# A change to a kernel

A Trainium2 kernel in raw Bass. Each change is traced through the code before it is run; then its result is given, and at the end why.

## The inputs

From the reference program:

~~~python
D_MODEL = 2048
BATCH = 1
SEQ = 256
DEPTH = 1
N_META = 16
BLOCK = 128
PAD = BLOCK - N_META
ATT_WIDTH = D_MODEL // 2
ATT_HEAD_DIM = 64
ATT_Q_HEADS = ATT_WIDTH // ATT_HEAD_DIM
ATT_KV_HEADS = 2
ATT_GROUP = ATT_Q_HEADS // ATT_KV_HEADS
ATT_KV_WIDTH = ATT_KV_HEADS * ATT_HEAD_DIM
WINDOW = 128
ROPE_THETA = 10000.0
RET_WIDTH = D_MODEL - ATT_WIDTH
RET_HEAD_DIM = 256
RET_HEADS = RET_WIDTH // RET_HEAD_DIM
MIX_WIDTH = ATT_WIDTH + RET_WIDTH
SPLITS = [ATT_WIDTH,
          ATT_WIDTH + ATT_KV_WIDTH,
          ATT_WIDTH + 2 * ATT_KV_WIDTH,
          ATT_WIDTH + 2 * ATT_KV_WIDTH + RET_WIDTH,
          ATT_WIDTH + 2 * ATT_KV_WIDTH + 2 * RET_WIDTH,
          ATT_WIDTH + 2 * ATT_KV_WIDTH + 3 * RET_WIDTH]
IN_COLS = ATT_WIDTH + 2 * ATT_KV_WIDTH + 4 * RET_WIDTH
PEER_HEADS = 8
PEER_N_KEYS = 128
PEER_N_EXPERTS = PEER_N_KEYS * PEER_N_KEYS
PEER_D_KEY = 256
PEER_HALF = PEER_D_KEY // 2
PEER_TOPK = 16
PEER_TOKEN_BLOCK = 128
LN_EPS = 1e-5
def setup_inputs(seed: int = 0) -> dict:
    key = jax.random.key(seed)
    ks = jax.random.split(key, 16)
    nrm = lambda k, shape: jax.random.normal(k, shape, jnp.float32)
    x = nrm(ks[0], (BATCH, SEQ, D_MODEL))
    meta_tokens = nrm(ks[1], (N_META, D_MODEL))
    ln_in_g = 1.0 + 0.02 * nrm(ks[2], (D_MODEL,))
    ln_in_b = 0.02 * nrm(ks[3], (D_MODEL,))
    beta = DEEPNORM_BETA
    col_scale = jnp.concatenate([
        jnp.ones((ATT_WIDTH + ATT_KV_WIDTH,), jnp.float32),
        jnp.full((ATT_KV_WIDTH,), beta, jnp.float32),
        jnp.ones((2 * RET_WIDTH,), jnp.float32),
        jnp.full((RET_WIDTH,), beta, jnp.float32),
        jnp.ones((RET_WIDTH,), jnp.float32)])
    w_in = nrm(ks[4], (DEPTH, D_MODEL, IN_COLS)) * (D_MODEL ** -0.5) * col_scale
    att_sinks = 0.5 * nrm(ks[5], (DEPTH, ATT_Q_HEADS))
    w_out = nrm(ks[6], (DEPTH, MIX_WIDTH, D_MODEL)) * (MIX_WIDTH ** -0.5) * beta
    ln_mix_g = 1.0 + 0.02 * nrm(ks[7], (DEPTH, D_MODEL))
    ln_mix_b = 0.02 * nrm(ks[8], (DEPTH, D_MODEL))
    peer_wq = nrm(ks[9], (DEPTH, D_MODEL, PEER_HEADS * PEER_D_KEY)) * (D_MODEL ** -0.5)
    peer_subkeys = nrm(ks[10], (DEPTH, PEER_HEADS, 2, PEER_N_KEYS, PEER_HALF)) * (PEER_HALF ** -0.5)
    peer_u = nrm(ks[11], (DEPTH, PEER_N_EXPERTS, D_MODEL)) * (D_MODEL ** -0.5)
    peer_v = nrm(ks[12], (DEPTH, PEER_N_EXPERTS, D_MODEL)) * beta
    ln_ffn_g = 1.0 + 0.02 * nrm(ks[13], (DEPTH, D_MODEL))
    ln_ffn_b = 0.02 * nrm(ks[14], (DEPTH, D_MODEL))
    return {"x": x, "meta_tokens": meta_tokens, "ln_in_g": ln_in_g, "ln_in_b": ln_in_b,
            "w_in": w_in, "att_sinks": att_sinks, "w_out": w_out,
            "ln_mix_g": ln_mix_g, "ln_mix_b": ln_mix_b,
            "peer_wq": peer_wq, "peer_subkeys": peer_subkeys, "peer_u": peer_u, "peer_v": peer_v,
            "ln_ffn_g": ln_ffn_g, "ln_ffn_b": ln_ffn_b}
def setup_inputs(seed=0):
    import zlib
    import numpy as np
    out = dict(_drawn_inputs(seed))
    spreads = {}
    factors = {'att_sinks': 8.0, 'ln_ffn_g': 2.779, 'ln_ffn_b': 2.788}
    for name, (base, spread) in spreads.items():
        noise = np.random.default_rng([zlib.crc32(name.encode()), seed]).standard_normal(out[name].shape)
        drawn = base * np.exp(spread * noise) if base else spread * noise
        out[name] = __import__('jax').numpy.asarray(drawn.astype(out[name].dtype))
    for name, factor in factors.items():
        out[name] = (out[name] * factor).astype(out[name].dtype)
    return out
~~~

## The kernel

This version passes the check below. Parts that the changes do not touch are left out, as marked.

~~~python
import math
from contextlib import ExitStack
import concourse.bass as bass
from concourse import mybir
F32 = mybir.dt.float32
F32R = mybir.dt.float32r
U32 = mybir.dt.uint32
ALU = mybir.AluOpType
ACT = mybir.ActivationFunctionType
AX = mybir.AxisListType
P = 128
D = 2048
KC = D // P
META = 16
TILES = 2
TOK = TILES * P
KEYS = META + TOK
GCOLS = 512
QK = 2
LOADS = KC // QK
LATE = 3 * LOADS // 4
NRAW, NSPLIT = 4, 6
STAGES = 3
AQ_HEADS, AHD = 16, 64
RET_HEADS, RHD = 4, 256
COL_AK = AQ_HEADS * AHD
COL_RET = COL_AK + 4 * AHD
LN_EPS = 1e-5
ALPHA = 2.0 ** 0.25
NEG = -1e30
NORM_TILES = (TILES, 1, TILES, TILES)
PH, TOPK, NKEY = 8, 16, 128
PICKS = PH * TOPK
PARTS = PH
SLOTS = (8, 4)
OCT = 8
TURNS = TOPK // OCT
GROUP = 4
PAIR = GROUP // 2
BANKS = 4
GRID_BANKS = 2
ROUNDS = P // (BANKS * GROUP)
FILLS = BANKS * 2
POOL_FILLS = (3, 7)
HOT_SLOTS = 3
V_RAW, V_SPLIT = 4, 2
C_ROPE_A = 0
C_ROPE_R = C_ROPE_A + 3 * 64
C_MASK = C_ROPE_R + 3 * 256
C_DECAY = C_MASK + 144 + 256
C_END = C_DECAY + RET_HEADS * 2 * TOK
def projection_groups():
    groups = [("aq", 0, 512, (0, 1)), ("aq", 512, 512, (0, 1)), ("akv", COL_AK, 256, (0, 1, 2))]
    width = RET_HEADS * RHD
    for pair in range(2):
        for n, kind in enumerate(("rq", "rk", "rv", "rg")):
            groups.append((kind, COL_RET + n * width + pair * 512, 512,
                           (0, 1) if kind in ("rq", "rg") else (0, 1, 2)))
    return groups
GROUPS = projection_groups()
def schedule():
    turn = lambda g: [("turn", g, b) for b in GROUPS[g][3]]
    rope = lambda g: [("rope", g, b) for b in GROUPS[g][3]]
    copy = lambda g: [("copy", g, b) for b in GROUPS[g][3]]
    att = [(g, t) for g in range(2) for t in range(TILES)]
    s = [("ln", "in"), ("proj", 0), ("ln", "meta")] + turn(0) + [("proj", 1)] + rope(0) + turn(1)
    s += [("proj", 2)] + rope(1) + turn(2) + copy(2) + [("proj", 3)] + rope(2) + turn(3)
    s += [("proj", 4)] + rope(3) + turn(4) + [("attS", *att[0])]
    s += [("proj", 5)] + copy(5) + rope(4) + [("attO", *att[0]), ("attS", *att[1])]
    s += [("proj", 6)] + copy(6) + [("retS", 0), ("attO", *att[1]), ("attS", *att[2]), ("retO", 0)]
    s += [("proj", 7)] + turn(7) + [("retS", 1), ("attO", *att[2]), ("retT", 0), ("attS", *att[3]), ("retO", 1)]
    s += [("proj", 8)] + rope(7) + turn(8) + [("attO", *att[3]), ("retT", 1)]
    s += [("proj", 9)] + rope(8) + copy(9) + [("retS", 2)]
    s += [("proj", 10)] + copy(10) + [("retO", 2)]
    s += [("out", 0, 0, 2), ("retS", 3), ("retT", 2), ("out", 0, 2, 4), ("retO", 3), ("out", 0, 4, LATE)]
    s += [("retT", 3), ("out", 0, LATE, LOADS)]
# ... lines 77 to 85 left out
SCHED = schedule()
class Plan:
    def __init__(self):
# ... lines 89 to 99 left out
        def tile(key, engines):
            self.unit[key] = len(self.readers)
            self.readers.append(tuple(engines))
        for job in SCHED:
# ... lines 104 to 130 left out
            if kind == "rope":
                self.stage[job] = self.stage[("turn", *job[1:])] = len(self.stage_t)
                self.stage_t.append(self.t[job][0])
        self.freed = []
# ... lines 135 to 140 left out
PLAN = Plan()
def build(nc, x, meta, ln_in_g, ln_in_b, w_in, sinks, w_out, ln_mix_g, ln_mix_b, wq, subkeys,
          peer_u, peer_v, ln_ffn_g, ln_ffn_b, consts, ident_c, iota_c, out):
    with ExitStack() as ctx:
        sem = lambda name: ctx.enter_context(nc.semaphore(name))
        def at(name, shape, offset, dt=F32):
            return nc.alloc_sbuf_tensor_at(name, [P] + shape, dt, offset=offset)
        small = lambda name, shape, dt=F32: ctx.enter_context(nc.sbuf_tensor(name, [P] + shape, dt))
        ident = small("ident", [P])
        iota = small("iota", [P])
        stats = small("stats", [TILES, 4, 6])
        mv = small("mv", [TILES, 2])
        rstd = small("rstd", [2, TILES])
        ids = small("ids", [TILES, PICKS], U32)
        gates = small("gates", [TILES, PICKS])
        sink = small("sink", [AQ_HEADS])
        mx = small("mx", [4, 8])
        gn = small("gn", [2, TILES])
        gsum = small("gsum", [2, PH])
        lot = [small(f"lot{i}", [3, BANKS * GROUP]) for i in range(2)]
        idq = small("idq", [2, OCT], U32)
        KB = 1024
        r_stream = -(-nc.sbuf_base // 32) * 32
        r_hT = r_stream + 4 * (4 * TOK + 4 * KEYS + 5 * GCOLS)
        r_work = r_hT + 4 * KC * KEYS
        r_qT = r_work + 8 * KB
        r_rest = r_qT + 8 * KB
        r_hT_lo = r_rest
        r_mix = r_hT_lo + 4 * KC * KEYS
        r_raw = r_mix + 32 * KB
        r_split = r_raw + NRAW * QK * 4 * GCOLS
        r_tab = r_split + NSPLIT * 2 * QK * 4 * GCOLS
# ... lines 173 to 180 left out
        mixT = at("mixT", [KC, TOK], r_mix, F32R)
        mixT_lo = at("mixT_lo", [KC, TOK], r_mix + 16 * KB, F32R)
        w_raw = at("w_raw", [NRAW, QK, GCOLS], r_raw)
        w_hi = at("w_hi", [NSPLIT, QK, GCOLS], r_split, F32R)
# ... lines 185 to 191 left out
        pqT = at("pqT", [2 * PH, TOK], r_mix)
        skT = at("skT", [2 * PH, NKEY], r_mix + 16 * KB)
        subn = at("subn", [4, P], r_mix + 24 * KB)
        work = at("work", [8 * TOK], r_work)
        prob = work[:, :].rearrange("p (h k) -> p h k", h=8)
        qT = at("qT", [8, TOK], r_qT)
        stage = at("stage", [STAGES, GCOLS], r_misc)
        pT = at("pT", [2, 4, P], r_misc + 6 * KB)
        kT = at("kT", [2, KEYS], r_misc + 10 * KB)
        av = at("av", [3, P], r_misc + 10 * KB + 8 * KEYS)
        sT = at("sT", [5 * P], r_misc + 10 * KB + 8 * KEYS + 12 * P)
        gated = at("gated", [TILES, RHD], r_misc + 10 * KB + 8 * KEYS + 32 * P)
        r_tail = r_rest + 4 * NKEY * TOK
        grid = at("grid", [NKEY, TOK], r_rest)
        U = [at(f"U{i}", [D], r) for i, r in enumerate((r_tail, r_tail + 8 * KB, r_hT, r_hT + 8 * KB)
                                                      + (r_rest, r_rest + 8 * KB, r_raw + 16 * KB, r_raw + 24 * KB))]
        hot = [[at(f"hot{e}{i}", [2, PAIR, P], r + 2 * KB * i) for i in range(n)]
               for e, n, r in ((0, 2, r_tail + 16 * KB), (1, HOT_SLOTS, r_tail + 8 * KB))]
        turned = at("turned", [3, P], r_tail + 20 * KB)
        square = at("square", [2, 256], r_tail + 22 * KB)
        alphaI = at("alphaI", [P], r_tail + 20 * KB + 12 * P)
        halves = at("halves", [TILES, 2, PICKS], r_stream + 16 * KB)
        dots = at("dots", [TILES * PICKS], r_hT + 16 * KB)
        v_raw = [at(f"v_raw{i}", [D], r) for i, r in enumerate((r_work, r_qT, r_tail, r_tail + 8 * KB))]
        v_hi = [at(f"v_hi{i}", [D], r, F32R) for i, r in enumerate((r_hT, r_stream))]
        v_lo = [at(f"v_lo{i}", [D], r + 8 * KB, F32R) for i, r in enumerate((r_hT, r_stream))]
        g_hi = at("g_hi", [V_SPLIT, TOK], r_tail + 16 * KB, F32R)
        g_lo = at("g_lo", [V_SPLIT, TOK], r_tail + 18 * KB, F32R)
        gb_last = at("gb_last", [2, D], r_rest)
        result = at("result", [TILES, D], r_rest + 16 * KB)
        h_saved = nc.dram_tensor("h_saved", (TOK, D), F32, kind="Internal").ap()
        def psum(name, dt=F32):
            return ctx.enter_context(nc.psum_tensor(name, [P, 512], dt))
# ... lines 225 to 231 left out
        hi_done = sem("hi_done")
        lo_done = {"pool": sem("lo_done_pool"), "dve": sem("lo_done_dve")}
        w_used = sem("w_used")
        saved, back = sem("saved"), sem("back")
        tables_in = sem("tables_in")
        pj_full = sem("pj_full")
        pj_read = {"dve": sem("pj_read_dve"), "act": sem("pj_read_act")}
        t_full, t_hi = sem("t_full"), sem("t_hi")
        t_read = {"dve": sem("t_read_dve"), "act": sem("t_read_act")}
        d_full, d_read = sem("d_full"), sem("d_read")
        stage_full = sem("stage_full")
        dve_step = sem("dve_step")
        act_step = sem("act_step")
        norm_var, norm_sd = sem("norm_var"), sem("norm_sd")
        ln_part, ln_done = sem("ln_part"), sem("ln_done")
        soft_max, soft_exp, soft_prob = sem("soft_max"), sem("soft_exp"), sem("soft_prob")
        ret_gated = sem("ret_gated")
        gate_ready, keys_taken = sem("gate_ready"), sem("keys_taken")
        gvar, gsd = sem("gvar"), sem("gsd")
        picks_ready = sem("picks_ready")
        fexp_in, fexp_out = sem("fexp_in"), sem("fexp_out")
        def rope_tab(kind, b, n):
            half = AHD // 2 if kind[0] == "a" else RHD // 2
            o = (C_ROPE_A if kind[0] == "a" else C_ROPE_R) + b * 2 * half
            return consts_sb[0:n, o:o + half], consts_sb[0:n, o + half:o + 2 * half]
# ... lines 257 to 264 left out
        loads += [(src, g * GCOLS, GCOLS, q) for src in (w_out, wq) for g in range(4) for q in range(LOADS)]
        first_out = len(GROUPS) * LOADS
        first_wq = first_out + 4 * LOADS
        last_unit = [PLAN.unit[("proj", g, GROUPS[g][3][-1])] for g in range(len(GROUPS))]
        last_unit += [PLAN.unit[(kind, g, b)] for kind, b in (("out", 1), ("pq", 3)) for g in range(4)]
        def wait_used(eng, n):
            group, q = divmod(n, LOADS)
            if q == LOADS - 1:
                eng.wait_ge(pj_full, last_unit[group] + 1)
            else:
                eng.wait_ge(w_used, group * (LOADS - 1) + q + 1)
        def lo_by(n):
            return "dve" if n >= first_out + 2 * LOADS - 2 else "pool"
        def wait_split(eng, n):
            eng.wait_ge(lo_done[lo_by(n)], sum(lo_by(m) == lo_by(n) for m in range(n + 1)))
        def split_rest(eng, n):
            cols = loads[n][2]
            eng.tensor_tensor(w_lo[:, n % NSPLIT, :, 0:cols], w_raw[:, n % NRAW, :, 0:cols],
                              w_hi[:, n % NSPLIT, :, 0:cols].bitcast(F32), ALU.subtract).then_inc(lo_done[lo_by(n)], 1)
        def wait_t_read(eng, t):
            last, count = PLAN.t_read[t]
            eng.wait_ge(t_read[last], count)
        sub_in_q = [sem(f"sub_in{i}") for i in range(4)]
        u_in = [sem(f"u_in{i}") for i in range(SLOTS[0])]
        u_free = sem("u_free")
        ids_staged = sem("ids_staged")
        slot_seen = sem("slot_seen")
        lot_taken = [sem(f"lot_taken{i}") for i in range(2)]
        gelus, weights, weights_t, turned_ready = sem("gelus"), sem("weights"), sem("weights_t"), sem("turned_ready")
        hot_full, hot_used = [sem(f"hot_full{i}") for i in range(2)], sem("hot_used")
        grid_read = sem("grid_read")
        alpha_ready, seeded = sem("alpha_ready"), sem("seeded")
        v_in = [sem(f"v_in{i}") for i in range(V_RAW)]
        g_rounded = sem("g_rounded")
        v_added = sem("v_added")
        v_rounded, v_split, v_used = sem("v_rounded"), sem("v_split"), sem("v_used")
        out_done = sem("out_done")
        acc = [tb + db, pj]
        by_key = lambda n: qT[:, n, :].rearrange("p (m k) -> p m k", m=16)
        sv, si, sif = by_key(0), by_key(1).bitcast(U32), by_key(2)
        fv = qT[:, 3, 0:PICKS].rearrange("p (m k) -> p m k", m=8)
        fi = qT[:, 3, PICKS:].bitcast(U32).rearrange("p (m k) -> p m k", m=8)
        by_half = lambda n: qT[:, n, :].rearrange("p (s m k) -> p s m k", s=2, m=8)
# ... lines 308 to 310 left out
        def _(sp):
# ... lines 312 to 316 left out
            sp.dma_start(xm, meta).then_inc(x_in[2], 16)
            sp.dma_start(iota[:, :], iota_c).then_inc(consts_in, 16)
            sp.dma_start(sink[:, :], sinks.partition_broadcast(P)).then_inc(consts_in, 16)
            for n, (src, c0, cols, q) in enumerate(loads):
                if n >= NRAW:
                    wait_split(sp, n - NRAW)
# ... lines 323 to 346 left out
            def load_chunk(c, k):
                sp.dma_start(v_raw[k][:, :], peer_v[bass.ts(c, P), :]).then_inc(v_in[k], 16)
            for k in range(V_RAW):
                if k == 0:
# ... lines 351 to 353 left out
                if k == 3:
                    sp.wait_ge(hot_used, 2 + TILES * ROUNDS * FILLS)
                load_chunk(k, k)
            for first, end in ((1, 16), (16, NKEY // V_RAW)):
# ... lines 358 to 372 left out
        def _(pe):
            def unit_bank(u):
                if u >= 4:
                    for e, n in PLAN.freed[u - 4].items():
                        pe.wait_ge(pj_read[e], n)
                return pj[u % 4]
            def t_bank(t):
                if t >= 2:
                    wait_t_read(pe, t - 2)
                return tb[t % 2]
            def d_bank(d):
                if d >= 2:
                    pe.wait_ge(d_read, d - 1)
                return db[d % 2]
            def product(units, group, q0, q1, lhs, rows_of, cols, ready=None):
                for q in range(q0, q1):
                    n = group * LOADS + q
# ... lines 390 to 406 left out
            for job in SCHED:
# ... lines 408 to 467 left out
                    def pv(pair):
                        wait_t_read(pe, PLAN.t[job][pair])
                        for e in range(2):
                            o = out_bank[64 * e:64 * e + 64, pair * P:(pair + 1) * P]
                            nc.tensor.matmul(o, av[0:n0, 2 if tile == 0 else 0, 64 * g:64 * g + 64],
                                             pT[0:n0, pair % 2, 2 * e, :], start=True, stop=False)
                            last = nc.tensor.matmul(o, av[:, tile, 64 * g:64 * g + 64],
                                                    pT[:, pair % 2, 2 * e + 1, :], start=False, stop=True)
                        return last
# ... lines 477 to 510 left out
                elif kind == "retO":
# ... lines 512 to 520 left out
                    nc.tensor.matmul(bank[:, RHD:2 * RHD], sT[:, 2 * P:3 * P], v(1), start=False,
                                     stop=True).then_inc(d_full, 1)
                elif kind == "retT":
                    hd = job[1]
# ... lines 525 to 578 left out
            for e in ("act", "dve"):
                pe.wait_ge(t_read[e], max(n for last, n in PLAN.t_read if last == e))
            pe.wait_ge(d_read, sum(map(len, PLAN.d.values())))
            pe.wait_ge(pj_read["act"], PLAN.freed[-1]["act"])
            def seed(tile, c):
                return nc.tensor.matmul(acc[tile][c][:, :], alphaI[:, :], h[:, tile, c * 512:(c + 1) * 512],
                                        start=True, stop=False, skip_group_check=True)
            for tile in range(TILES):
                if tile == 1:
# ... lines 588 to 590 left out
                bank = acc[0][1]
                for s_, src in enumerate((halves[:, tile, 0, :], halves[:, tile, 1, :],
                                          dots[:, tile * PICKS:(tile + 1) * PICKS])):
                    last = nc.tensor.transpose(bank[:, s_ * P:(s_ + 1) * P], src, ident[:, :])
                last.then_inc(weights_t, 1)
                if tile == 1:
                    for c in range(GRID_BANKS, 4):
                        seed(1, c)
                    pe.wait_ge(turned_ready, TILES)
                    seed(0, 1)
                with pe.Fori(0, ROUNDS) as i:
                    r = i + tile * ROUNDS
                    for b in range(BANKS):
                        pe.wait_ge(grid_read, r * BANKS + b + 1)
                        bank = pj[b % GRID_BANKS]
                        for f in range(2):
                            g = 2 * b + f
                            if tile == 0:
                                pe.wait_ge(hot_full[0], i * FILLS + g + 1)
                                src = hot[0][f]
                            elif g in POOL_FILLS:
                                m = POOL_FILLS.index(g)
                                pe.wait_ge(hot_full[0], i * len(POOL_FILLS) + (ROUNDS * FILLS + m + 1))
                                src = hot[0][m]
                            else:
                                m = sum(x not in POOL_FILLS for x in range(g))
                                pe.wait_ge(hot_full[1], i * (FILLS - len(POOL_FILLS)) + m + 1)
                                src = hot[1][m % HOT_SLOTS]
                            for j in range(PAIR):
                                o = (PAIR * f + j) * P
                                last = nc.tensor.matmul(bank[:, o:o + P], src[:, 1, j, :], src[:, 0, j, :],
                                                        start=True, stop=True)
                            last.then_inc(hot_used, 1)
            pe.wait_ge(grid_read, GRID_BANKS + TILES * ROUNDS * BANKS)
            for c in range(GRID_BANKS):
                last = seed(1, c)
            last.then_inc(seeded, 1)
            def chunk(c, k):
                pe.wait_ge(v_split, c + 1)
                for tile in range(TILES):
                    cols = slice(tile * P, (tile + 1) * P)
                    for n in range(4):
                        d = slice(n * 512, (n + 1) * 512)
                        for g, v in ((g_hi, v_hi), (g_hi, v_lo), (g_lo, v_hi)):
                            last = nc.tensor.matmul(acc[tile][n][:, :], g[:, k, cols], v[k][:, d],
                                                    start=False, stop=False, skip_group_check=True)
                    last.then_inc(v_added if tile == 0 else v_used, 1)
            with pe.Fori(0, NKEY // V_SPLIT) as i:
# ... lines 639 to 641 left out
        def _(act):
            steps = [0]
            def link(ins):
                steps[0] += 1
                ins.then_inc(act_step, 1)
                act.wait_ge(act_step, steps[0])
            def norm_sqrt(n):
                act.wait_ge(norm_var, n + 1)
                sd = rstd[:, 0, 0:NORM_TILES[n]]
                nc.scalar.activation(sd, sd, ACT.Sqrt).then_inc(norm_sd, 1)
            def gate_exp(tile):
                act.wait_ge(fexp_in, (tile + 1) * PARTS)
                nc.scalar.activation(gates[:, tile, :], gates[:, tile, :], ACT.Exp).then_inc(fexp_out, 1)
            rounded = [0]
            def round_weights(until):
                for n in range(rounded[0], min(until, len(loads))):
                    act.wait_ge(raw_in[n % NRAW], 16 * (n // NRAW + 1))
                    if n >= NSPLIT:
                        wait_used(act, n - NSPLIT)
                    cols = loads[n][2]
                    nc.scalar.copy(w_hi[:, n % NSPLIT, :, 0:cols], w_raw[:, n % NRAW, :, 0:cols]).then_inc(hi_done, 1)
                    rounded[0] = n + 1
            for job in SCHED:
# ... lines 665 to 689 left out
                elif kind == "rope":
# ... lines 691 to 702 left out
                    dst = {"aq": lambda: qT[:, 4 * g:4 * g + 4, b * P:(b + 1) * P],
                           "akv": lambda: kT[:, :, k0:k1],
                           "rq": lambda: rqT[:, :, b * P:(b + 1) * P],
                           "rk": lambda: rkT[:, :, k0:k1]}[gk]()
                    nc.scalar.copy(dst, src).then_inc(t_read["act"], 1)
                elif kind == "copy":
                    _, g, b = job
# ... lines 710 to 716 left out
                    if GROUPS[g][0] == "akv":
                        act.wait_ge(pj_read["dve"], PLAN.freed[u]["dve"])
                        nc.scalar.copy(av[0:n, b, :], pj[u % 4][0:n, P:2 * P]).then_inc(pj_read["act"], 1)
                    elif GROUPS[g][0] == "rv":
                        nc.scalar.copy(rv[0:n, b, :], pj[u % 4][0:n, :]).then_inc(pj_read["act"], 1)
                    else:
                        nc.scalar.activation(rg[:, b, :], pj[u % 4][:, :], ACT.Silu).then_inc(pj_read["act"], 1)
# ... lines 724 to 731 left out
                elif kind == "attO":
                    _, g, tile = job
                    n0 = META if tile == 0 else P
                    for pair, t in enumerate(PLAN.t[job]):
# ... lines 736 to 738 left out
                        if tile == 0:
                            nc.scalar.copy(dst[0:META, :, 0, :], src[0:META, :, 0, :])
                            nc.scalar.copy(dst[:, :, 1, :], src[:, :, 1, :]).then_inc(t_read["act"], 1)
                        else:
                            nc.scalar.copy(dst, src).then_inc(t_read["act"], 1)
                elif kind == "retO":
                    act.wait_ge(gvar, job[1] + 1)
                    nc.scalar.activation(gn[:, 1, :], gn[:, 1, :], ACT.Sqrt).then_inc(gsd, 1)
                elif kind == "retT":
# ... lines 748 to 750 left out
                    c0 = 8 + 2 * hd
                    nc.scalar.copy(mixT[:, c0:c0 + 2, :].rearrange("p c (t n) -> p t c n", t=2),
                                   tb[t % 2][:, :].rearrange("p (t c n) -> p t c n", t=2, c=2)).then_inc(t_hi, 1)
                elif kind == "subT":
                    t = PLAN.t[job][0]
                    act.wait_ge(t_full, t + 1)
                    nc.scalar.copy(skT[:, 4 * job[1]:4 * job[1] + 4, :],
                                   tb[t % 2][:, :].rearrange("p (c n) -> p c n", c=4)).then_inc(t_read["act"], 1)
                elif kind == "pq":
                    for b in range(4):
                        u = PLAN.unit[("pq", job[1], b)]
                        act.wait_ge(pj_full, u + 1)
                        nc.scalar.copy(pqT[:, 4 * job[1] + b, :], pj[u % 4][:, 0:TOK]).then_inc(pj_read["act"], 1)
                elif kind == "ps":
                    _, tile, b = job
                    if (tile, b) == (1, 0):
                        act.wait_ge(keys_taken, PARTS)
                    u = PLAN.unit[job]
                    act.wait_ge(pj_full, u + 1)
                    nc.scalar.copy(work[:, b * 512:(b + 1) * 512], pj[u % 4][:, :]).then_inc(pj_read["act"], 1)
            def turn_over(tile):
                act.wait_ge(u_free, SLOTS[0] + (tile + 1) * PICKS)
                d = dots[:, tile * PICKS:(tile + 1) * PICKS]
                nc.scalar.activation(d, d, ACT.Gelu).then_inc(gelus, 1)
                act.wait_ge(weights_t, tile + 1)
                nc.scalar.copy(turned[:, :, :], acc[0][1][:, 0:3 * P].rearrange("p (s t) -> p s t", s=3)
                               ).then_inc(turned_ready, 1)
            def copy_grids(r, tile, first):
                for b in range(BANKS):
                    act.wait_ge(hot_used, 2 + r * FILLS + 2 * b + 2)
                    nc.scalar.copy(grid[:, :, bass.ds(first + b * GROUP, GROUP)].rearrange("p a t -> p t a"),
                                   pj[b % GRID_BANKS][:, :].rearrange("p (t a) -> p t a", t=GROUP)).then_inc(grid_read, 1)
            gate_exp(0)
            turn_over(0)
            for r in range(ROUNDS):
                if r == ROUNDS - 2:
                    gate_exp(1)
                copy_grids(r, 0, r * BANKS * GROUP)
            def round_rows(k, loaded, used=None):
                act.wait_ge(v_in[k], loaded * 16)
                if used is not None:
                    act.wait_ge(v_used, used)
                nc.scalar.copy(v_hi[k % V_SPLIT][:, :], v_raw[k][:, :]).then_inc(v_rounded, 1)
            def round_grid(c, k):
                nc.scalar.copy(g_hi[:, k % V_SPLIT, :], grid[:, bass.ds(c, 1), :].rearrange("p a t -> p (a t)")
                               ).then_inc(g_rounded, 1)
            turn_over(1)
            round_rows(0, 1)
            with act.Fori(0, ROUNDS) as i:
                copy_grids(i + ROUNDS, 1, i * (BANKS * GROUP) + P)
            act.wait_ge(grid_read, GRID_BANKS + TILES * ROUNDS * BANKS)
            round_grid(0, 0)
            for k in range(1, V_RAW):
                if k == 1:
                    act.wait_ge(seeded, 1)
                round_rows(k, 1, k - 1 if k >= V_SPLIT else None)
                round_grid(k, k)
            with act.Fori(1, NKEY // V_RAW) as i:
                for k in range(V_RAW):
                    round_rows(k, i + 1, i * V_RAW + (k - 1))
                    round_grid(i * V_RAW + k, k)
            norm_sqrt(3)
        dve_steps = [0]
        def link(ins):
            dve_steps[0] += 1
            ins.then_inc(dve_step, 1)
            nc.vector.wait_ge(dve_step, dve_steps[0])
        def take_lot(eng, lot_, taken, r, i):
            eng.tensor_copy(lot_[:, :, :], turned[:, :, bass.ts(i, BANKS * GROUP)]).then_inc(taken, 1)
            eng.wait_ge(taken, r + 1)
        def fill_hot(eng, lot_, rows_, f, tokens, done):
            for j in tokens:
                one = lambda s: lot_[:, s, f * PAIR + j:f * PAIR + j + 1]
                eng.tensor_scalar(rows_[:, 0, j, :], iota[:, :], one(0), None, ALU.is_equal)
                last = eng.tensor_scalar(rows_[:, 1, j, :], iota[:, :], one(1), one(2), ALU.is_equal, ALU.mult)
            if tokens[-1] == PAIR - 1:
                last.then_inc(done, 1)
        def norm_rows(number, n=P):
            tiles = slice(0, NORM_TILES[number])
            for tile in range(NORM_TILES[number]):
                last = nc.vector.bn_aggr(mv[0:n, tile, :], stats[0:n, tile, :, :].rearrange("p a b -> p (a b)"))
            link(last)
            if n < P:
                link(nc.vector.memset(rstd[:, 0, tiles], 1.0))
            nc.vector.tensor_scalar_add(rstd[0:n, 0, tiles], mv[0:n, tiles, 1], LN_EPS).then_inc(norm_var, 1)
            nc.vector.wait_ge(norm_sd, number + 1)
            link(nc.vector.reciprocal(rstd[0:n, 1, tiles], rstd[0:n, 0, tiles]))
        def norm_columns(parts, gain_bias, done):
            for dst, src, n, tile, cols in parts:
                last = nc.vector.scalar_tensor_tensor(out=dst, in0=src, scalar=mv[0:n, tile, 0:1],
                                                      in1=gain_bias[0:n, 0, cols], op0=ALU.subtract, op1=ALU.mult)
            link(last)
            for dst, src, n, tile, cols in parts:
                nc.vector.scalar_tensor_tensor(out=dst, in0=dst, scalar=rstd[0:n, 1, tile:tile + 1],
                                               in1=gain_bias[0:n, 1, cols], op0=ALU.mult, op1=ALU.add).then_inc(done, 1)
        @block.vector
        def _(dve):
            def best_keys(tile, part):
# ... lines 849 to 852 left out
                def step(f):
                    for s, m in enumerate(ms):
                        last = f(s, m)
                    link(last)
                step(lambda s, m: nc.vector.max(sv[:, m, 0:8], s3[:, m, :]))
                step(lambda s, m: nc.vector.max_index(si[:, m, 0:8], sv[:, m, 0:8], s3[:, m, :]))
                step(lambda s, m: nc.vector.match_replace(rest[s], sv[:, m, 0:8], s3[:, m, :], -3e38))
                step(lambda s, m: nc.vector.max(sv[:, m, 8:16], rest[s]))
                step(lambda s, m: nc.vector.max_index(si[:, m, 8:16], sv[:, m, 8:16], rest[s]))
                both = slice(2 * part, 2 * part + 2)
                nc.vector.tensor_copy(sif[:, both, :], si[:, both, :]).then_inc(keys_taken, 1)
            def picks(tile, part):
                dve.wait_ge(keys_taken, tile * PARTS + part + 1)
# ... lines 866 to 893 left out
            def norm_gates(tile):
                dve.wait_ge(fexp_out, tile + 1)
                gv = by_pick(gates[:, tile, :])
                link(nc.vector.reduce_sum(gsum[:, 0, :], gv, AX.X))
                link(nc.vector.reciprocal(gsum[:, 1, :], gsum[:, 0, :]))
                link(nc.vector.tensor_tensor(gv, gv, gsum[:, 1, :].unsqueeze(2).to_broadcast([P, PH, TOPK]), ALU.mult))
            def rope(src, dst, heads, half, cos, sin, n, twice):
                r = lambda a: a[0:n, 0:heads * 2 * half].rearrange("p (a s c) -> p a s c", a=heads, s=2)
                bc = lambda tab: tab.unsqueeze(1).unsqueeze(1).to_broadcast([n, heads, 2, half])
                a, b = r(ropeA), r(ropeB)
                s4 = src.rearrange("p (a s c) -> p a s c", a=heads, s=2)
                nc.vector.tensor_tensor(a, s4, bc(cos), ALU.mult)
                ins = nc.vector.tensor_tensor(b, s4, bc(sin), ALU.mult)
                ins.then_inc(pj_read["dve"], 1)
                return a, b
            def ln_rest(t, part, src):
                dve.wait_ge(t_hi, PLAN.t_split[t] + 1)
                nc.vector.tensor_tensor(hT_lo[part], src, hT[part].bitcast(F32), ALU.subtract).then_inc(t_read["dve"], 1)
            split = [0]
            def split_weights(until):
                for n in range(split[0], min(until, len(loads))):
                    if lo_by(n) == "dve":
                        dve.wait_ge(hi_done, n + 1)
                        split_rest(nc.vector, n)
                    split[0] = n + 1
            for job in SCHED:
# ... lines 920 to 940 left out
                    def rests(q):
                        for tile in range(TILES):
                            t = PLAN.t[job][TILES * q + tile]
                            part = (slice(None), slice(4 * q, 4 * q + 4), slice(*spots[tile]))
                            ln_rest(t, part, tb[t % 2][:, :].rearrange("p (k n) -> p k n", k=4))
# ... lines 946 to 995 left out
                elif kind == "attS":
# ... lines 997 to 1001 left out
                    if n:
                        before = ("attO", (n - 1) // 2, (n - 1) % 2)
                        dve.wait_ge(t_full, PLAN.t[before][3] + 1)
                    for i, d in enumerate(PLAN.d[job]):
                        dve.wait_ge(d_full, d + 1)
# ... lines 1007 to 1087 left out
            for j in range(TILES * PARTS):
                tile = j // PARTS
                after = divmod(j + 2, PARTS) if j + 2 < TILES * PARTS else None
                for turn in range(TURNS):
                    for n in range((j * TURNS + turn) * OCT, (j * TURNS + turn + 1) * OCT):
                        slot = n % SLOTS[tile]
                        row = U[slot][:, :]
                        before = tile * (PICKS // SLOTS[0])
                        dve.wait_ge(u_in[slot], (before + (n - tile * PICKS) // SLOTS[tile] + 1) * 16)
                        nc.vector.tensor_tensor_reduce(out=row, in0=row, in1=h[:, tile, :], scale=1.0,
                                                       scalar=0.0, op0=ALU.mult, op1=ALU.add,
# ... lines 1099 to 1102 left out
                    norm_gates(tile)
                if j % PARTS == PARTS - 1:
                    dve.wait_ge(gelus, tile + 1)
                    d = dots[:, tile * PICKS:(tile + 1) * PICKS]
                    nc.vector.tensor_tensor(d, d, gates[:, tile, :], ALU.mult).then_inc(weights, 1)
                if after:
                    picks(*after)
            dve.wait_ge(turned_ready, 2)
            mine = [f for f in range(FILLS) if f not in POOL_FILLS]
            with dve.Fori(0, ROUNDS) as i:
                take_lot(nc.vector, lot[1], lot_taken[1], i, i)
                for m, f in enumerate(mine):
                    before = mine[m - HOT_SLOTS] if m >= HOT_SLOTS else mine[m - HOT_SLOTS + len(mine)] - FILLS
                    dve.wait_ge(hot_used, i * FILLS + (2 + ROUNDS * FILLS + before + 1))
                    fill_hot(nc.vector, lot[1], hot[1][m % HOT_SLOTS], f, range(PAIR), hot_full[1])
                dve.wait_ge(hot_full[1], (i + 1) * len(mine))
            def split_chunk(c, k):
                dve.wait_ge(v_rounded, c + 1)
                nc.vector.tensor_tensor(v_lo[k % V_SPLIT][:, :], v_raw[k][:, :], v_hi[k % V_SPLIT][:, :].bitcast(F32),
                                        ALU.subtract)
                dve.wait_ge(g_rounded, c + 1)
                nc.vector.tensor_tensor(g_lo[:, k % V_SPLIT, :], grid[:, bass.ds(c, 1), :].rearrange("p a t -> p (a t)"),
                                        g_hi[:, k % V_SPLIT, :].bitcast(F32), ALU.subtract).then_inc(v_split, 1)
            with dve.Fori(0, NKEY // V_RAW) as i:
                for k in range(V_RAW):
# ... lines 1128 to 1135 left out
            for tile in range(TILES):
                for half in range(2):
                    groups = [(c, slice(512 * c, 512 * c + 512)) for c in (2 * half, 2 * half + 1)]
                    norm_columns([(result[:, tile, cols], acc[tile][c][:, :], P, tile, cols) for c, cols in groups],
                                 gb_last, ln_part)
        @block.gpsimd
        def _(pool):
            for n in range(len(loads)):
                if lo_by(n) == "pool":
                    pool.wait_ge(hi_done, n + 1)
                    split_rest(nc.gpsimd, n)
            nc.gpsimd.engine_nop().then_inc(u_free, SLOTS[0])
            nc.gpsimd.engine_nop().then_inc(hot_used, 2)
            nc.gpsimd.engine_nop().then_inc(grid_read, GRID_BANKS)
            ids_flat = ids[:, :, :].rearrange("p t n -> p (t n)")
            def gather(n, turn, k, slots):
                pool.wait_ge(u_free, n * OCT + (k + 1 + SLOTS[0] - slots))
                nc.gpsimd.sem_inc(slot_seen, 1)
                nc.gpsimd.indirect_dma_start(
                    out=U[k % slots][:, :], out_offset=None, in_=peer_u,
                    in_offset=bass.IndirectOffsetOnAxis(ap=idq[:, turn, k:k + 1], axis=0)
                ).then_inc(u_in[k % slots], 16)
            for tile in range(TILES):
                with pool.Fori(0, PARTS) as i:
                    part = i + tile * PARTS
                    pool.wait_ge(picks_ready, part + 1)
                    for turn in range(TURNS):
                        n = part * TURNS + turn
                        nc.gpsimd.tensor_copy(idq[:, turn, :], ids_flat[:, bass.ts(n, OCT)]).then_inc(ids_staged, 1)
                        pool.wait_ge(ids_staged, n + 1)
                        for k in range(OCT):
# ... lines 1167 to 1169 left out
                            if tile == 1:
                                if turn == 0 and k == 0:
                                    pool.wait_ge(turned_ready, 1)
                                    take_lot(nc.gpsimd, lot[0], lot_taken[0], i, i)
                                f = turn * (OCT // PAIR) + k // PAIR
                                if k % PAIR == 0:
                                    pool.wait_ge(hot_used, i * FILLS + f + 1)
                                    nc.gpsimd.sem_inc(slot_seen, 1)
                                fill_hot(nc.gpsimd, lot[0], hot[0][f % 2], f, (k % PAIR,), hot_full[0])
                    if tile == 1:
                        pool.wait_ge(hot_full[0], (i + 1) * FILLS)
                        nc.gpsimd.sem_inc(slot_seen, 1)
            pool.wait_ge(turned_ready, 2)
            with pool.Fori(0, ROUNDS) as i:
                take_lot(nc.gpsimd, lot[0], lot_taken[0], i + ROUNDS, i)
                for m, f in enumerate(POOL_FILLS):
                    pool.wait_ge(hot_used, i * FILLS + (2 + ROUNDS * FILLS - FILLS + f + 1))
                    nc.gpsimd.sem_inc(slot_seen, 1)
                    fill_hot(nc.gpsimd, lot[0], hot[0][m], f, range(PAIR), hot_full[0])
                pool.wait_ge(hot_full[0], i * len(POOL_FILLS) + (ROUNDS * FILLS + len(POOL_FILLS)))
                nc.gpsimd.sem_inc(slot_seen, 1)
def constants():
    import numpy as np
    f = np.float32
    c = np.zeros((P, C_END), f)
    for b, first in ((0, META), (1, META + P), (2, 0)):
        pos = (first + np.arange(P)).astype(f)
        for dh, o in ((AHD, C_ROPE_A), (RHD, C_ROPE_R)):
            inv = f(10000.0) ** (-np.arange(0, dh, 2, dtype=f) / f(dh))
            ang = (pos[:, None] * inv[None, :]).astype(f)
            w = dh // 2
            c[:, o + b * dh:o + b * dh + w] = np.cos(ang.astype(np.float64))
            c[:, o + b * dh + w:o + (b + 1) * dh] = np.sin(ang.astype(np.float64))
    i = np.arange(P)[:, None]
    for o, lo, keys, tile in ((C_MASK, 0, META + P, 0), (C_MASK + META + P, META, TOK, 1)):
        diff = (META + tile * P + i) - (lo + np.arange(keys)[None, :])
        c[:, o:o + keys] = np.where((diff >= 0) & (diff < 128), 0.0, NEG)
    q = np.arange(TOK)[None, :]
    for hd in range(RET_HEADS):
        g = 1.0 - 2.0 ** (-5.0 - hd)
        own = np.where(q - i >= 0, g ** np.maximum(q - i, 0).astype(np.float64), 0.0)
        met = g ** (q + META - i).astype(np.float64)
        o = C_DECAY + hd * 2 * TOK
        c[:, o:o + TOK] = own * RHD ** -0.5
        c[:, o + TOK:o + 2 * TOK] = met * RHD ** -0.5
    return c, np.eye(P, dtype=f), np.tile(np.arange(P, dtype=f), (P, 1))
def kernel(x, meta_tokens, ln_in_g, ln_in_b, w_in, att_sinks, w_out, ln_mix_g, ln_mix_b,
# ... lines 1217 to 1221 left out
    consts, ident, iota = constants()
# ... lines 1223 to 1233 left out
    for name, value in given.items():
        arrays["in_" + name] = a = np.ascontiguousarray(value)
        args.append(nc.dram_tensor("in_" + name, a.shape, mybir.dt.from_np(a.dtype), kind="ExternalInput").ap())
    out = nc.dram_tensor("layer_out", (TOK, D), F32, kind="ExternalOutput").ap()
# ... lines 1238 to 1241 left out
~~~

## The check

Each version is built for the chip and then run in the instruction-level simulator with its race detector on. The run must end, and the outputs must be finite and agree with the reference within bounds. A version can fail by a data race, a semaphore race, a deadlock, NaN or inf, wrong values, a read of memory that it has not written, or a refusal by the build. The simulator fills memory that was never written with NaN and refuses most reads of bytes that still belong to an earlier tile.

## Change 1, to the kernel above

~~~diff
--- before.py
+++ after.py
@@ -41,7 +41,7 @@
 GRID_BANKS = 2
 ROUNDS = P // (BANKS * GROUP)
 FILLS = BANKS * 2
-POOL_FILLS = (3, 7)
+POOL_FILLS = (1, 4, 7)
 HOT_SLOTS = 3
 V_RAW, V_SPLIT = 4, 2
 C_ROPE_A = 0
@@ -157,6 +157,7 @@
         mx = small("mx", [4, 8])
         gn = small("gn", [2, TILES])
         gsum = small("gsum", [2, PH])
+        lot_a = small("lot_a", [BANKS * GROUP])
         lot = [small(f"lot{i}", [3, BANKS * GROUP]) for i in range(2)]
         idq = small("idq", [2, OCT], U32)
         KB = 1024
@@ -205,8 +206,9 @@
         grid = at("grid", [NKEY, TOK], r_rest)
         U = [at(f"U{i}", [D], r) for i, r in enumerate((r_tail, r_tail + 8 * KB, r_hT, r_hT + 8 * KB)
                                                       + (r_rest, r_rest + 8 * KB, r_raw + 16 * KB, r_raw + 24 * KB))]
-        hot = [[at(f"hot{e}{i}", [2, PAIR, P], r + 2 * KB * i) for i in range(n)]
-               for e, n, r in ((0, 2, r_tail + 16 * KB), (1, HOT_SLOTS, r_tail + 8 * KB))]
+        hot = [[at(f"hot{e}{i}", [2, PAIR, P], r) for i, r in enumerate(places)]
+               for e, places in enumerate(((r_tail + 16 * KB, r_tail + 18 * KB, r_tail + 14 * KB),
+                                           [r_tail + 8 * KB + 2 * KB * i for i in range(HOT_SLOTS)]))]
         turned = at("turned", [3, P], r_tail + 20 * KB)
         square = at("square", [2, 256], r_tail + 22 * KB)
         alphaI = at("alphaI", [P], r_tail + 20 * KB + 12 * P)
@@ -241,7 +243,7 @@
         d_full, d_read = sem("d_full"), sem("d_read")
         stage_full = sem("stage_full")
         dve_step = sem("dve_step")
-        act_step = sem("act_step")
+        act_step, a_step = sem("act_step"), sem("a_step")
         norm_var, norm_sd = sem("norm_var"), sem("norm_sd")
         ln_part, ln_done = sem("ln_part"), sem("ln_done")
         soft_max, soft_exp, soft_prob = sem("soft_max"), sem("soft_exp"), sem("soft_prob")
@@ -292,6 +294,7 @@
         lot_taken = [sem(f"lot_taken{i}") for i in range(2)]
         gelus, weights, weights_t, turned_ready = sem("gelus"), sem("weights"), sem("weights_t"), sem("turned_ready")
         hot_full, hot_used = [sem(f"hot_full{i}") for i in range(2)], sem("hot_used")
+        hot_a = sem("hot_a")
         grid_read = sem("grid_read")
         alpha_ready, seeded = sem("alpha_ready"), sem("seeded")
         v_in = [sem(f"v_in{i}") for i in range(V_RAW)]
@@ -611,6 +614,7 @@
                             elif g in POOL_FILLS:
                                 m = POOL_FILLS.index(g)
                                 pe.wait_ge(hot_full[0], i * len(POOL_FILLS) + (ROUNDS * FILLS + m + 1))
+                                pe.wait_ge(hot_a, i * len(POOL_FILLS) + m + 1)
                                 src = hot[0][m]
                             else:
                                 m = sum(x not in POOL_FILLS for x in range(g))
@@ -775,17 +779,25 @@
                 act.wait_ge(weights_t, tile + 1)
                 nc.scalar.copy(turned[:, :, :], acc[0][1][:, 0:3 * P].rearrange("p (s t) -> p s t", s=3)
                                ).then_inc(turned_ready, 1)
-            def copy_grids(r, tile, first):
-                for b in range(BANKS):
+            def copy_grids(r, first, banks):
+                for b in banks:
                     act.wait_ge(hot_used, 2 + r * FILLS + 2 * b + 2)
                     nc.scalar.copy(grid[:, :, bass.ds(first + b * GROUP, GROUP)].rearrange("p a t -> p t a"),
                                    pj[b % GRID_BANKS][:, :].rearrange("p (t a) -> p t a", t=GROUP)).then_inc(grid_read, 1)
+            def fill_a(i, m):
+                rows_a, f = hot[0][m][:, 0, :, :], POOL_FILLS[m]
+                for j in range(PAIR):
+                    t = f * PAIR + j
+                    last = nc.scalar.activation(rows_a[:, j, :], iota[:, :], ACT.Abs, bias=lot_a[:, t:t + 1], scale=-1.0)
+                last.then_inc(a_step, 1)
+                act.wait_ge(a_step, i * (len(POOL_FILLS) + 1) + m + 2)
+                nc.scalar.activation(rows_a, rows_a, ACT.Relu, bias=1.0, scale=-1.0).then_inc(hot_a, 1)
             gate_exp(0)
             turn_over(0)
             for r in range(ROUNDS):
                 if r == ROUNDS - 2:
                     gate_exp(1)
-                copy_grids(r, 0, r * BANKS * GROUP)
+                copy_grids(r, r * BANKS * GROUP, range(BANKS))
             def round_rows(k, loaded, used=None):
                 act.wait_ge(v_in[k], loaded * 16)
                 if used is not None:
@@ -796,8 +808,16 @@
                                ).then_inc(g_rounded, 1)
             turn_over(1)
             round_rows(0, 1)
+            act.wait_ge(turned_ready, TILES)
             with act.Fori(0, ROUNDS) as i:
-                copy_grids(i + ROUNDS, 1, i * (BANKS * GROUP) + P)
+                nc.scalar.copy(lot_a[:, :], turned[:, 0, bass.ts(i, BANKS * GROUP)]).then_inc(a_step, 1)
+                act.wait_ge(a_step, i * (len(POOL_FILLS) + 1) + 1)
+                place = i * (BANKS * GROUP) + P
+                fill_a(i, 0)
+                fill_a(i, 1)
+                copy_grids(i + ROUNDS, place, (0,))
+                fill_a(i, 2)
+                copy_grids(i + ROUNDS, place, range(1, BANKS))
             act.wait_ge(grid_read, GRID_BANKS + TILES * ROUNDS * BANKS)
             round_grid(0, 0)
             for k in range(1, V_RAW):
@@ -818,10 +838,11 @@
         def take_lot(eng, lot_, taken, r, i):
             eng.tensor_copy(lot_[:, :, :], turned[:, :, bass.ts(i, BANKS * GROUP)]).then_inc(taken, 1)
             eng.wait_ge(taken, r + 1)
-        def fill_hot(eng, lot_, rows_, f, tokens, done):
+        def fill_hot(eng, lot_, rows_, f, tokens, done, both=True):
             for j in tokens:
                 one = lambda s: lot_[:, s, f * PAIR + j:f * PAIR + j + 1]
-                eng.tensor_scalar(rows_[:, 0, j, :], iota[:, :], one(0), None, ALU.is_equal)
+                if both:
+                    eng.tensor_scalar(rows_[:, 0, j, :], iota[:, :], one(0), None, ALU.is_equal)
                 last = eng.tensor_scalar(rows_[:, 1, j, :], iota[:, :], one(1), one(2), ALU.is_equal, ALU.mult)
             if tokens[-1] == PAIR - 1:
                 last.then_inc(done, 1)
@@ -1112,7 +1133,8 @@
             with dve.Fori(0, ROUNDS) as i:
                 take_lot(nc.vector, lot[1], lot_taken[1], i, i)
                 for m, f in enumerate(mine):
-                    before = mine[m - HOT_SLOTS] if m >= HOT_SLOTS else mine[m - HOT_SLOTS + len(mine)] - FILLS
+                    last = max(x for x in range(len(mine)) if x % HOT_SLOTS == m % HOT_SLOTS)
+                    before = mine[m - HOT_SLOTS] if m >= HOT_SLOTS else mine[last] - FILLS
                     dve.wait_ge(hot_used, i * FILLS + (2 + ROUNDS * FILLS + before + 1))
                     fill_hot(nc.vector, lot[1], hot[1][m % HOT_SLOTS], f, range(PAIR), hot_full[1])
                 dve.wait_ge(hot_full[1], (i + 1) * len(mine))
@@ -1185,7 +1207,7 @@
                 for m, f in enumerate(POOL_FILLS):
                     pool.wait_ge(hot_used, i * FILLS + (2 + ROUNDS * FILLS - FILLS + f + 1))
                     nc.gpsimd.sem_inc(slot_seen, 1)
-                    fill_hot(nc.gpsimd, lot[0], hot[0][m], f, range(PAIR), hot_full[0])
+                    fill_hot(nc.gpsimd, lot[0], hot[0][m], f, range(PAIR), hot_full[0], both=False)
                 pool.wait_ge(hot_full[0], i * len(POOL_FILLS) + (ROUNDS * FILLS + len(POOL_FILLS)))
                 nc.gpsimd.sem_inc(slot_seen, 1)
 def constants():
~~~

### Trace

1. Hunks in order.
 - `POOL_FILLS` goes from (3, 7) to (1, 4, 7).
 - `lot_a` is a new small tensor, 16 fp32 = 64 bytes.
 - `hot[0]` gains a third slot at r_tail+14 KB; `hot[1]` keeps +8, +10 and +12 KB.
 - New semaphores are `a_step` and `hot_a`.
 - PE adds a wait on `hot_a` for the tile 1 Pool fills.
 - `copy_grids` takes a list of banks, and `fill_a` is new on ACT.
 - The ACT tile 1 loop gains a copy to `lot_a` and three `fill_a` calls.
 - `fill_hot` gains `both`.
 - DVE's `before` is recomputed.
 - Pool's tile 1 fills pass `both=False`.

2. Space. The small tensors come to 512+512+192+16+16+1024+1024+64+128+16+64+384+64 = 4016 bytes, now 4080. `r_rest` is r_stream + 18688 + 17408 + 16384 = +52480; `r_tail` is +131072 more = +183552; `square` ends at +24576 = +208128. With 4080 this is 212208 against 208 KiB = 212992, which leaves 784 before the starting base, padding and omitted tensors. The omitted tensors are in left-out lines, as is the end of `r_misc`. The third slot lies inside the old tail. Only 64 bytes of growth remain, a small open risk.

3. Places of the slots. A slot is 2·2·128·4 = 2 KB. `hot[0]` covers +16..18, +18..20 and +14..16 KB; `hot[1]` covers +8..14 KB. They do not overlap each other or `turned` at +20 KB. But +14..16 KB lies in `U1` (+8..16) and `v_raw[3]` (+8..16). Can a gather into U1 still be alive? ACT's `turn_over(1)` waits `u_free` at 8+256, after every dot product has consumed its row, and Pool enters its tile 1 fills after `turned_ready` 2, which follows that wait. For the far end, SP loads `v_raw[3]` after `hot_used` 2+128, the last tile 1 matmul. Both ends are ordered.

4. DVE indices. `mine` = [0, 2, 3, 5, 6], in slots 0, 1, 2, 0, 1. For m=0 `last` is 3, so `before` = 5-8 = -3; m=1: 6-8 = -2; m=2: 3-8 = -5; m=3: 0; m=4: 2. The wait is 8i+66+before+1. At i=1, m=0 it is 72: 66 plus six fills of round 0, fills 0 to 5, so fill 5 in slot 0 is read. m=1 waits 73, fill 6. m=2 waits 70, fill 3. At i=7, m=4 it waits 125, fill 2 of that round. PE's m for g = 0, 2, 3, 5, 6 is 0..4 and it waits `hot_full[1]` at 5i+m+1, against five increments a round. The slots agree on both sides.

5. Pool counts. Tile 0 leaves `hot_full[0]` at 64. Each tile 1 round adds 3; PE waits 3i+64+m+1 and Pool ends a round on 3i+67. At i=7 these give 86, 87, 88 and 88. Pool's reuse wait at i=1, m=0 (f=1) is 8+58+2 = 68, after fill 1 of round 0. At i=0 the same wait is only 60, although slot 0 was read by fill 62 of tile 0. Does that leave a race? Pool has first passed `turned_ready` 2; the ACT instruction that raised it follows the tile 0 `copy_grids`, whose last wait is 2+56+6+2 = 66, all 64 fills. The weak number is covered.

6. ACT slot reuse. `fill_a` contains no `hot_used` wait. Before round i, ACT finished `copy_grids` for round i-1, whose b=3 wait is 2+8r+8, every fill of that round including 1, 4 and 7. For i=0 the last tile 0 wait was 66. At i=4 the preceding wait has r=11 and value 98, the end of round 3. So all three slots are free before the Abs writes. Pool's tile 0 writes of the same row halves precede their matmuls, which precede that count. In tile 1 ACT writes `[:, 0, :, :]`, the first 1 KB, and Pool writes `[:, 1, j, :]`, the second 1 KB. No byte is shared.

7. `a_step`. A round adds one for `lot_a` and one per fill, four in all. The waits are 4i+1, then 4i+2, 4i+3 and 4i+4. At i=0: 1, 2, 3, 4; at i=3: 13..16; at i=7: 29..32. Only ACT raises it. The j=0 Abs has no increment, yet the Relu reads both halves. The Trainium skill's PSUM page calls ScalarE's queue strict FIFO, but issue order alone is not the argument: the increment on the j=1 Abs, the later instruction of that FIFO, is awaited before the Relu. The next round overwrites `lot_a` only after 4i+4, so the bias reads are done. `lot_a` itself is read after its own counted wait, which avoids the stale pointer-operand hazard the Trainium skill describes in "VectorE: DVE Perf Modes".

8. First reads. `turned` is written by ACT itself; the new wait on `turned_ready` at 2 precedes the `lot_a` copy. Slice `bass.ts(i, 16)` runs from 0..16 to 112..128. `iota` is new to ACT. Is its load ordered? It shares `consts_in` with the other constants; the waits are in left-out lines, but the tile 0 chain from Pool's fills, which read `iota`, through PE to `hot_used` reaches ACT first. Nothing rewrites `turned` within these rounds.

9. Arithmetic. Abs yields |id - iota| because scale is -1 and bias is the id. Relu yields max(0, 1-|id - iota|). The old `is_equal` needed exact integer ids to match, so the result is exactly 1 at one column and 0 elsewhere. `t = f*PAIR+j` is 2, 3, 8, 9, 14, 15, the same columns that Pool reads. Matmul uses `src[:, 0]` as the moving operand and `src[:, 1]` as stationary, unchanged. The values match the former ones.

10. Legality. Abs and Relu are filler in every table set per the Trainium skill, and "ScalarE: Activation LUTs" allows a [128,1] bias and an immediate. All operands are fp32 in SBUF. The constant bias 1.0 may need a builder constant; the printed lines do not settle that, a small refusal risk.

11. Deadlock. For tile 1 round i, PE's b=0 needs only older grid copies and `fill_a(i, 0)`; b=1 adds no ACT fill. b=2 needs copy 0 of this round and fill 4, and ACT makes fills 1 and 4 before copy 0. Copy 0 waits on fills 0 and 1 alone. Fill 7 is made after copy 0, while b=3 needs copy 1, which waits on fills 0..3. DVE's f=5 needs fill 0 read. No edge returns to a later ACT item. `hot_a` waits 3i+m+1, at most 24 of 24.

12. Other places. The tile 0 call `copy_grids(r, r*16, range(BANKS))` writes the same columns in the same order. The tile 1 call starts at 16i+128, with b=0 first and then 1..3, so the `grid_read` order is kept. `g_hi` and `g_lo` at +16 and +18 KB are written after all grid copies, hence after the last hot matmul. `both=True` remains the default for DVE and Pool's tile 0 fills.

13. Weighing. No count, slot or byte range disagreed. The riskiest new access is ACT's Abs write to `hot[0][m]` without its own wait; `act.wait_ge(hot_used, 2 + r * FILLS + 2 * b + 2)` at b=3 of the preceding round closes it. What remains is the constant bias and the 64 bytes of space. The forecast is a pass.

Verdict before the run: it passes the check (chance of passing: 87 in 100).

### Result

The version passed the check.

## Why change 1 passed

A near version failed with a data race:

~~~text
RaceCondition: Single-core race (core 0)
WRITE(hot10_88) without proper synchronization with prior op READ(hot10_88) which is PE instruction #3009, but this WRITE is only synchronized with PE instructions through #3006.
Prior Instruction I-3980 :  PE Matmult wait:S[hot_full1]>=R[PE_tmp_3977] out=[dt.float32@pj0_set+256:[[512, 128], [1, 128]]] in=[dt.float32@hot10_88_set:[[512, 128], [1, 128]], dt.float32@hot10_88_set+256:[[512, 128], [1, 128]]] start_tensor_calc=True stop_tensor_calc=True tile_size=(128, 128) tile_position=(0, 0) 
[cut]
~~~

From that version to this one:

~~~diff
--- before.py
+++ after.py
@@ -1134,5 +1134,6 @@
                 take_lot(nc.vector, lot[1], lot_taken[1], i, i)
                 for m, f in enumerate(mine):
-                    before = mine[m - HOT_SLOTS] if m >= HOT_SLOTS else mine[m - HOT_SLOTS + len(mine)] - FILLS
+                    last = max(x for x in range(len(mine)) if x % HOT_SLOTS == m % HOT_SLOTS)
+                    before = mine[m - HOT_SLOTS] if m >= HOT_SLOTS else mine[last] - FILLS
                     dve.wait_ge(hot_used, i * FILLS + (2 + ROUNDS * FILLS + before + 1))
                     fill_hot(nc.vector, lot[1], hot[1][m % HOT_SLOTS], f, range(PAIR), hot_full[1])
~~~

The easiest place to break was DVE's reuse wait for `hot[1]`. With `POOL_FILLS = (1, 4, 7)`, `mine` is [0, 2, 3, 5, 6]. Five entries do not divide by `HOT_SLOTS = 3`, so slots run 0, 1, 2, 0, 1 and restart at 0 each round.

The near version took `mine[m - HOT_SLOTS + len(mine)]`. For m=0 this is fill 3, giving a wait of 8i+62. Slot 0 was last read by fill 5, which needs 8i+64. For m=1 it waited 8i+64 where fill 6 needs 8i+65. For m=2 it waited longer than needed.

The message fits m=0: the unprotected WRITE is to `hot10`, and the prior matmul reads it and writes `pj0` at offset 256. Fill 5 does so with b=2, f=1, j=0. The `last = max(...)` line picks the last index with the same remainder, giving waits 8i+64, 8i+65 and 8i+62.

The old formula was right for (3, 7): six entries are a multiple of 3. The rule, from code and message, is that a slot write must wait for that slot's latest matmul.

ACT's unguarded Abs writes are held by the preceding round's b=3 wait in `copy_grids`.

On a chip. No chip run of this version is shown, and a pass in the simulator leaves that open.

The trace in hindsight. Step 4 decided it: it recounted -3, -2 and -5 and matched slots on both sides, though it did not say what the old formula gave. Step 11 has one false phrase: "b=0 needs only older grid copies and `fill_a(i, 0)`". Fill 0 also waits on `hot_full[1]`, and fill 1 on `hot_full[0]`. The finding stands, since those producers need only earlier fills. Step 2's space total, step 3's `u_free` increments and step 8's `iota` load rested partly on left-out lines. The pass settles the space and the constant bias 1.0 for the build, and the `iota` order for the simulator.

To carry over. When a change alters how many fills rotate through a fixed number of slots and the rotation restarts each round, recompute the last reader of every slot in the preceding round; index arithmetic that adds the list length holds only when that length is a multiple of the slot count.
